# A change to a kernel

A Trainium2 kernel in raw Bass. Each change is traced through the code before it is run; then its result is given, and at the end why.

## The inputs

From the reference program:

~~~python
D_MODEL = 1024
BATCH = 1
SEQ = 512
DEPTH = 2
DEC_BATCH = 8
DEC_SEQ = 1
PAST_LEN = 256
PAGE_SIZE = 128
HEAD_DIM = 64
D_PLE = 256
A_HEADS = 8
A_BRANCHES = ((128, 1), (512, 4), (2048, 16))
A_WIN_MAX = max(w for w, _ in A_BRANCHES)
B_HEADS = 4
B_DK = 64
B_DV = 128
B_GATE_RANK = 16
B_GATE_TAU = 16.0
B_CHUNK = 64
C_HEADS = 16
C_KV_HEADS = 4
C_IDX_HEADS = 8
C_IDX_DIM = 64
C_TOPK_MAX = 256
D_FF = ((8 * D_MODEL + 3 * 256 - 1) // (3 * 256)) * 256
N_BUCKETS = 32
REL_MAX_DIST = A_WIN_MAX
BIAS_HEADS = max(A_HEADS, C_HEADS)
Q_BLOCK = 128
NORM_EPS = 1e-6
N_AB = (DEPTH + 1) // 2
N_C = DEPTH // 2
AB_SPLITS = (A_HEADS * HEAD_DIM, A_HEADS * HEAD_DIM, A_HEADS * HEAD_DIM,
             B_HEADS * B_DK, B_HEADS * B_DK, B_HEADS * B_DV, B_GATE_RANK, B_HEADS * B_DV)
C_SPLITS = (C_HEADS * HEAD_DIM, C_KV_HEADS * HEAD_DIM, C_KV_HEADS * HEAD_DIM,
            C_IDX_HEADS * C_IDX_DIM, C_IDX_DIM, C_IDX_HEADS)
~~~

The reference program's inputs, by name, type and shape:

~~~text
x_prompt: float32 [1, 512, 1024]
x_sample: float32 [8, 1, 1024]
cache_a_k: float32 [1, 8, 256, 8, 64]
cache_a_v: float32 [1, 8, 256, 8, 64]
state_b: float32 [1, 8, 4, 64, 128]
cache_c_k: float32 [1, 20, 128, 4, 64]
cache_c_v: float32 [1, 20, 128, 4, 64]
cache_c_ik: float32 [1, 20, 128, 64]
page_table: int32 [8, 2]
p_prompt: float32 [2, 1, 512, 256]
p_sample: float32 [2, 8, 1, 256]
rel_bias: float32 [32, 16]
g_mix: float32 [2, 1024]
w_in_ab: float32 [1, 1024, 3088]
a_q_norm: float32 [1, 64]
a_k_norm: float32 [1, 64]
b_gate_w2: float32 [1, 16, 256]
b_gate_b: float32 [1, 256]
b_out_norm: float32 [1, 128]
w_out_ab: float32 [1, 1024, 1024]
w_in_c: float32 [1, 1024, 2120]
c_q_norm: float32 [1, 64]
c_k_norm: float32 [1, 64]
c_ik_norm: float32 [1, 64]
w_out_c: float32 [1, 1024, 1024]
g_ffn: float32 [2, 1024]
w_ff1: float32 [2, 1024, 2816]
w_ff3: float32 [2, 1024, 2816]
w_ff2: float32 [2, 2816, 1024]
g_ple: float32 [2, 1024]
w_ple_gate: float32 [2, 1024, 1024]
w_ple_proj: float32 [2, 256, 1024]
~~~

## The kernel

This version passes the check below. Parts that the changes do not touch are left out, as marked.

~~~python
import math
from contextlib import ExitStack
import numpy as np
import concourse.bass as bass
from concourse import mybir
from concourse.alu_op_type import AluOpType as ALU
F32 = mybir.dt.float32
F32R = mybir.dt.float32r
I32 = mybir.dt.int32
ACT = mybir.ActivationFunctionType
AX = mybir.AxisListType
P = 128
# ... lines 13 to 70 left out
def build(nc, a):
# ... lines 72 to 79 left out
    with ctx:
# ... lines 81 to 111 left out
        yA = sb("yA", [P, AB_BLOCKS - 1, NT], scope=sA)
# ... lines 113 to 663 left out
            pool.sem_inc(S("hn_ok"), 2)
# ... lines 665 to 1372 left out
        def _(act):
# ... lines 1374 to 1686 left out
                        act.wait_ge(S("g_vt"), m + 1)
                        act.activation(vb[:, 2 * m:2 * m + 2, :, :],
                                       PS[:, 4 + m, :].rearrange("p (c i e) -> p c i e", c=2, i=2),
                                       ACT.Copy).then_inc(S("g_vc"), 1)
                if n == 13:
                    for i in range(2):
                        act.wait_ge(S("g_d"), i + 1)
                        by_chunk = cum[:, i, :].rearrange("p (c t) -> p c t", t=GC)
                        act.activation(decay[:, i, 0, :], by_chunk[:, :, GC // 2 - 1], ACT.Exp)
                        act.activation(decay[:, i, 1, :], by_chunk[:, :, GC - 1], ACT.Exp)
                        act.activation(zt[:, i, 0:SEQ], zn[:, i, 0:SEQ], ACT.Exp).then_inc(S("g_e1"), 1)
                        act.wait_ge(S("g_e1"), i + 1)
                        act.activation(zn[:, i, 0:SEQ], zn[:, i, 0:SEQ], ACT.Exp, scale=-1.0).then_inc(S("g_e2"), 1)
                    act.activation(eg[:], gs[:], ACT.Exp).then_inc(S("s_eg"), 1)
                if n == 14:
                    for i in range(2):
                        act.wait_ge(S("g_kt"), i + 1)
                        act.activation(kbt[:, i, :, :], PS[:, 4 + i, :].rearrange("p (c d) -> p c d", c=NCH),
                                       ACT.Copy).then_inc(S("g_ktc"), 1)
                if n in (18, 19):
                    for h in range(2 * (n - 18), 2 * (n - 17)):
                        act.wait_ge(S("g_o"), h + 1)
                        act.activation(yA[:, Y_BV + h, 0:SEQ], PS[:, 6 + h % 2, :], ACT.Copy).then_inc(S("g_oc"), 1)
                if n == 19:
                    act.dma_start(a["b_state"], st[:]).then_inc(S("b_out"), 16)
                if 20 <= n < 24:
                    p, par = (n - 20) // 2, n % 2
                    if n == 20:
                        act.wait_ge(S("rows_out"), 64)
                        act.wait_ge(S("g_oc"), 4)
                    head_bias(act, p, par, biasA, 2 * p + par)
                    h = n - 20
                    act.wait_ge(S("y_rs"), 17)
                    if h >= 2:
                        act.wait_ge(S("b_gt"), h - 1)
                    sigmoid(tmp[:, h % 2, :], yA[:, Y_BG + h, :], "b_e", 3 * h)
            def zero_half(par, part):
                other = slice(HD - HD * par, P - HD * par)
                act.activation(qA[part][par][other], zeros_of[other], ACT.Copy, scale=0.0).then_inc(S("zq"), 1)
            def first_staging(n):
                if n == AB_BLOCKS - 2:
                    act.wait_ge(S("b_out"), 16)
                elif n == AB_BLOCKS - 1:
                    act.wait_ge(S("s_kv"), 4)
                    zero_half(0, 1)
                    act.wait_ge(S("s_new"), 4)
                    act.dma_start(a["s_state"], s0[:]).then_inc(S("s_out"), 16)
                    act.wait_ge(S("hn_ok"), 4 + 2 + 2)
                    act.wait_ge(S("act_free"), 2)
                    for k, rows in ((act_hi, slice(0, HD)), (act_lo, slice(HD, P))):
                        act.activation(k[rows, 4:6, 0:SEQ], yA[rows, Y_K:Y_K + 2, 0:SEQ],
                                       ACT.Copy).then_inc(S("k_hi"), 1)
            last_head_rms, last_high = products_in(0, gla, first_staging)
            act.wait_ge(S("act_free"), 4)
            zero_half(1, 1)
            def new_key(b):
                if b >= 2:
                    act.wait_ge(S("s_ks"), b - 1)
                act.activation(key_place(b)[:, :, PAST], yA[:, Y_K:Y_K + 4, SEQ + b], ACT.Copy).then_inc(S("s_kn"), 1)
            def square_b(h):
                if h == 0:
                    act.wait_ge(S("b_o"), 1)
                    act.wait_ge(S("s_out"), 16)
                elif 2 <= h < 4:
                    act.wait_ge(S("b_n"), h - 1)
                if h < 4:
                    act.activation(nb[:, h % 2, :], yA[:, Y_BV + h, 0:SEQ], ACT.Square).then_inc(S("b_sq"), 1)
                else:
                    act.activation(nbs, yA[:, Y_BV:Y_BV + 4, SEQ:NT], ACT.Square).then_inc(S("b_sq"), 1)
            def rms_b(h):
                act.wait_ge(S("b_ss"), h + 1)
                r = nb[:, h % 2, :] if h < 4 else small[:, 96:128]
                act.activation(r, PS[:, 7, 0:512 if h < 4 else 4 * NS], ACT.Ln, bias=vecs[:, V_EPS:V_EPS + 1],
                               scale=1.0 / P).then_inc(S("b_ln"), 1)
                act.wait_ge(S("b_ln"), h + 1)
                act.activation(r, r, ACT.Exp, scale=-0.5).then_inc(S("b_rs"), 1)
            def high_b(h):
                act.activation(act_hi[:, 4 + h, :], yA[:, Y_BV + h, :], ACT.Copy).then_inc(S("b_hi"), 1)
            def sample_a(i):
                if i == 3:
# ... lines 1767 to 1776 stand in the diff
                    new_key(1)
                if i in (6, 7, 9, 10, 12, 13):
                    new_key(2 + (6, 7, 9, 10, 12, 13).index(i))
                if i in (6, 8, 11, 15, 16):
                    square_b((6, 8, 11, 15, 16).index(i))
                if i in (8, 11, 15, 19, 21):
                    rms_b((8, 11, 15, 19, 21).index(i))
                if i == 17:
                    act.wait_ge(S("sm_sx"), 1)
                    act.activation(psA, PS[:, 6, 0:NK], ACT.Exp, bias=sstA[:, 0:1],
                                   accum_out=sstA[:, 1:2]).then_inc(S("s_e"), 1)
                elif i == 20:
                    act.wait_ge(S("sm_pt"), 1)
                    act.wait_ge(S("sm_pz"), 1)
                    places = pzA.rearrange("p (b m) -> p b m", b=NS)[:, :, 0:P:NS]
                    places = places.rearrange("p b (m t) -> p b m t", t=4)
                    turned = PS[:, 6, 0:2 * P].rearrange("p (k g r t b) -> p b k g r t", k=2, g=2, r=2, t=4)
                    for g in range(2):
                        for kb in range(2):
                            ins = act.activation(places[:, :, 2 * kb:2 * kb + 2, 2 * g:2 * g + 2],
                                                 turned[:, :, kb, g, :, 2 * g:2 * g + 2], ACT.Copy)
                        ins.then_inc(S("sm_ptc"), 1)
                elif i == 28:
                    act.wait_ge(S("t_s"), 24)
                    act.wait_ge(S("b_g"), 5)
                    high_b(0)
                    high_b(2)
            attention(PAIRS_A, BASE_A, xsA, psA3, statA, sample_a)
            act.wait_ge(S("sm_o"), 2)
            for r in range(2):
                rows = slice(HD * r, HD * r + HD)
                act.activation(act_hi[rows, 0:4, SEQ:NT], sample_out_a(r), ACT.Copy).then_inc(S("sm_oh"), 1)
            act.wait_ge(S("t_s"), 32)
            high_b(1)
            high_b(3)
            ffn(0)
            def sample_index(b):
                act.wait_ge(S("d_s"), b + 1)
                if b >= 2:
                    act.wait_ge(S("d_a"), b - 1)
                act.activation(rel8[:, b % 2, :], PS[0:NS, 6, 0:NK], ACT.Relu).then_inc(S("d_r"), 1)
            def indexer(n):
                if n == 2:
                    norm(3)
                for j, (block, _) in enumerate(INDEX_AT):
                    if block == n:
                        index_relu(j)
                for b, (block, _) in enumerate(SAMPLE_AT[:NS]):
                    if block == n:
                        sample_index(b)
                if n in (12, 13):
                    zero_half(n - 12, 1)
                if n == 14:
                    act.wait_ge(S("d_z"), 3)
                    act.wait_ge(S("hn_ok"), 11 + 2)
                    act.activation(kcC[:, :, :, PAST], yC[:, 6:8, SEQ:SEQ + 4].rearrange("p t b -> p b t"),
                                   ACT.Copy).then_inc(S("C_st8"), 1)
                if 13 <= n < 17:
                    if n == 13:
                        act.wait_ge(S("i_a"), 24)
                    p, par = (n - 13) // 2, (n - 13) % 2
                    head_bias(act, p, par, biasC, head_c(p, par))
            def index_relu(j):
                W = P * (2 + j // 4)
                for r in range(2):
                    act.wait_ge(S("i_s"), 2 * j + r + 1)
                    if 2 * j + r >= 4:
                        act.wait_ge(S("i_a"), 2 * j + r - 3)
                    act.activation(reluC[:, (2 * j + r) % 4, 0:W], PS[:, 6 + r, 0:W], ACT.Relu).then_inc(S("i_r"), 1)
            def zero_half(par, part):
                if par == 0:
                    act.wait_ge(S("i_r"), 24)
                    act.wait_ge(S("d_z"), 3)
                other = slice(HD - HD * par, P - HD * par)
                act.activation(qC[part][par][other], zeros_of[other], ACT.Copy, scale=0.0).then_inc(S("zq"), 1)
            def sample_q(T):
                act.wait_ge(S("hn_ok"), 11 + 4 * T + 4 + 2)
                for r in range(2):
                    rows = slice(HD * r, HD * r + HD)
                    by_token = qzC_flat[rows, NS * P * T:NS * P * T + NS * (P + 1)].rearrange("p (b c) -> p b c", c=P + 1)
# ... lines 1857 to 2633 left out
~~~

## The check

Each version is built for the chip and then run in the instruction-level simulator with its race detector on. The run must end, and the outputs must be finite and agree with the reference within bounds. A version can fail by a data race, a semaphore race, a deadlock, NaN or inf, wrong values, a read of memory that it has not written, or a refusal by the build. The simulator fills memory that was never written with NaN and refuses most reads of bytes that still belong to an earlier tile. The race detector takes semaphore waits and drains, with what follows from them, as order. Queue order serves between TensorE's matmuls and transposes, except in the row-tile case below; on another engine it does not order a compute instruction's write after an earlier compute instruction's read, whatever the distance. It also counts as data races, when nothing orders them, two engines on one PSUM bank and 32-partition quadrant, reads included; two matmuls from different row tiles of one tiling mode into one bank and quadrant; and two Pool instructions in which different Q7 cores both read or both write the same 16 partitions, the cores being counted from each operand's start partition. A wait on an engine's compute instruction covers its earlier compute instructions. Most reads of SBUF or PSUM bytes last written under another tensor's name are refused, padding included.

## Change 1, to the kernel above

~~~diff
--- before.py
+++ after.py
@@ -1767,10 +1767,10 @@
                     last_head_rms()
                 elif i == 6:
                     last_high()
-                elif i == 4:
+                elif i == 18:
                     act.wait_ge(S("hn_ok"), 8 + 2)
                     act.dma_start(a["a_k"], yA[:, Y_K:Y_K + 4, :]).then_inc(S("kv_out"), 16)
-                elif i == 5:
+                elif i == 22:
                     act.dma_start(a["a_v"], yA[:, Y_V:Y_V + 4, :]).then_inc(S("kv_out"), 16)
                 if i == 4:
                     new_key(0)
~~~

### Trace

1. The single hunk is in `sample_a(i)`, the ACT hook passed to `attention(PAIRS_A, BASE_A, xsA, psA3, statA, sample_a)`.
   - First edit: the branch holding `act.wait_ge(S("hn_ok"), 8 + 2)` and the `a_k` DMA moves from trip 4 to trip 18. It touches yA[:, Y_K:Y_K+4, :], hn_ok and kv_out.
   - Second edit: the `a_v` DMA moves from trip 5 to trip 22. It touches yA[:, Y_V:Y_V+4, :] and kv_out.

2. Branch selection. The if/elif chain now tests 3, 6, 18, 22, then 17, 20 and 28 belong to a separate chain beginning `if i == 17`. The values 18 and 22 are unused in the first chain, so both branches are reachable provided the hook runs that far. It does: the same function uses trip 28, and `t_s` reaches 32. Each DMA is still issued exactly once, with its +16 on kv_out, in the order a_k then a_v, so the final kv_out total is unchanged.

3. DMA operands. Neither source view nor destination changes, and both remain HWDGE copies from ACT. The a_k transfer still follows hn_ok >= 10, so it reads finished keys. The a_v transfer follows the same wait on ACT's queue, four trips later instead of one. Its source order is therefore no weaker.

4. Could the later kv_out arrival block someone? The waits on kv_out are in left-out lines. In the printed ACT code between trips 4 and 22 there is no kv_out wait, and ACT's own waits there are on b_o, s_out, b_n, b_ss, sm_sx, sm_pt, sm_pz and s_ks. The producers of these are not printed, so no cycle can be shown.

5. Waits that leave trip 4. Before the change, trip 4 on ACT ran in this order: hn_ok >= 10, a_k DMA, then `if i == 4:` `new_key(0)` and the following `new_key(1)`. After it, trip 4 starts directly with new_key. What does new_key read? `act.activation(key_place(b)[:, :, PAST], yA[:, Y_K:Y_K + 4, SEQ + b], ACT.Copy)`: all four K blocks, Y_K to Y_K+3, at columns 512 and 513 for b = 0 and 1. Its only wait is `if b >= 2: act.wait_ge(S("s_ks"), b - 1)`, which is skipped for both.

6. Does an earlier ACT wait already cover these bytes? The last printed hn_ok wait is in `first_staging`: `act.wait_ge(S("hn_ok"), 4 + 2 + 2)`, value 8. It guards copies of `yA[rows, Y_K:Y_K + 2, 0:SEQ]`, hence K blocks 0 and 1 only. The value 10 guards the whole Y_K:Y_K+4 output. So counts 9 and 10 belong to K blocks 2 and 3, both read by new_key.

7. When can count 10 arrive? `last_head_rms()` is called at trip 3 on ACT, so the last head's scale is produced only there. The multiply that finishes the last block in yA runs after it, on another engine's schedule. `last_high()`, the other tail piece, runs at trip 6, after new_key. With the wait gone, ACT moves from trip 3's Exp to trip 4's Copy of Y_K+3 without a printed acknowledgement of that multiply.

8. Might attention's own wait between trips 3 and 4 give the order? The body of `attention` is left out. A wait on a compute instruction queued behind the normalisation on its engine would cover it, since such a wait covers earlier compute instructions there. No printed line shows this. A TensorE score wait alone would not name K blocks 2 and 3, because the early scores use the first pairs, which were staged under count 8.

9. Later new_key calls: trips 6, 7, 9, 10, 12 and 13 take b = 2 to 7, with s_ks waits reaching 6. These too precede trip 18. The s_ks wait follows sample scores of keys already copied, so it does not replace the missing order for b = 0 and 1.

10. Weighing. The DMAs themselves look sound. The deciding point is the read of yA[:, Y_K+2:Y_K+4, 512:514] at trip 4, which lost `hn_ok >= 10`. Its unfinished in-place normalisation would be a write unordered with that read, which the detector would report before any wrong value could be compared. An unseen wait in `attention` is the only thing that could close it. The forecast is a data race.

Verdict before the run: it fails with a data race (chance of passing: 27 in 100).

### Result

The version failed with a data race.

~~~text
RaceCondition: Single-core race (core 0)
READ(yA) without proper synchronization with prior op WRITE(yA) which is Pool instruction #128, but this READ is only synchronized with Pool instructions through #126.
Prior Instruction I-1800 :  PL TensorTensor out=[dt.float32@yA_set+11700:[[12480, 128], [1, 260]]] in=[dt.float32@yA_set+11700:[[12480, 128], [1, 260]], dt.float32@rs_set+260:[[1040, 128], [1, 260]]] op=AluOpType.mult  update:S[hn_ok]++1
Current Instruction I-14942 : ACT Activation out=[dt.float32@kcA_set+256:[[2056, 128], [257, 4]]] in=[dt.float32@yA_set+10912:[[12480, 128], [520, 4]], 0, 1, 0] func=ActivationFunctionType.Copy  update:S[s_kn]++1
~~~

## Trying a fix

Step 10 found this: the Copy updating `s_kn` reads `kcA`'s new keys from `yA_set+10912`, while Pool #128, updating `hn_ok`, writes `yA_set+11700`, in block Y_K+2; ACT knows Pool through #126. `hn_ok` at 10 must precede `new_key(0)`, and queue order then covers both DMAs.

~~~diff
--- before.py
+++ after.py
@@ -1769,9 +1769,9 @@
                     last_high()
                 elif i == 18:
-                    act.wait_ge(S("hn_ok"), 8 + 2)
                     act.dma_start(a["a_k"], yA[:, Y_K:Y_K + 4, :]).then_inc(S("kv_out"), 16)
                 elif i == 22:
                     act.dma_start(a["a_v"], yA[:, Y_V:Y_V + 4, :]).then_inc(S("kv_out"), 16)
                 if i == 4:
+                    act.wait_ge(S("hn_ok"), 8 + 2)
                     new_key(0)
                     new_key(1)
~~~

The wait returns to its old place in ACT's queue, before every `new_key` copy, so both K blocks counted by 9 and 10 are finished when read, and the DMAs at trips 18 and 22 follow it. No count changes. The remaining risk is a left-out `kv_out` wait: if its engine must feed ACT before trip 22, the later increments could deadlock the run, and a missing one could expose an overwrite of `yA`. Neither shows in printed lines. Chance of passing: 87 in 100.

The patched version passed the check.

The run confirms that the fault is gone with both DMAs kept at trips 18 and 22, and that no left-out `kv_out` wait deadlocks; the patched version was not run on a chip. The patch cures the fault and gives up nothing of the change but the wait's move to trip 18. The wait could also stand inside `new_key` for `b == 0`. "both K blocks counted by 9 and 10" rests on left-out lines.

## Why change 1 failed

The rule comes from the check: semaphore waits and drains, with what follows from them, give order, and a wait on an engine's compute instruction covers its earlier compute instructions. Before the change, the wait in the trip-4 branch stood ahead of the copies on ACT's queue, with only the start of the `a_k` DMA between.

The Trainium skill's overview says engines synchronise only through semaphores and that unsynchronised access is a real hazard, so a chip could copy an unnormalised key into `kcA`; not run.

The trace in hindsight. The forecast was right, and by the real cause. Steps 5 and 6 decided it.

Step 4 is false where it lists "ACT's own waits there are on b_o, s_out, b_n, b_ss, sm_sx, sm_pt, sm_pz and s_ks": `rms_b` also waits on `b_ln`, and trip 18 waits on `hn_ok`. It is also false that none of the listed semaphores has a printed producer: `first_staging` prints the one of `s_out`, the `s_state` DMA. Its open doubt is settled, since the patched version passed with both DMAs at their new trips.

Step 8 rested on the left-out body of `attention`; the message shows that nothing there supplied the order. Step 10 is false where it calls an unseen wait in `attention` "the only thing that could close it": `last_head_rms`, whose body is also left out, runs on ACT at trip 3 and could have held such a wait. Step 6's assignment of counts 9 and 10, and step 7's account of `last_head_rms`, also rested on left-out lines; the message names a write to the third K block, not the last.

To carry over. When a wait is moved, alone or with the instruction behind it, check which later instructions on the same engine relied on it, and compare all the bytes they touch with the order that the waits still ahead of them give.
